# A change to a kernel

A Trainium2 kernel in Tile. Each change is traced through the code before it is run; then its result is given, and at the end why.

## The reference

~~~python
import jax, jax.numpy as jnp
from jax import lax
import numpy as np
D_MODEL = 1024
BATCH = 1
SEQ = 512
DEPTH = 2
DEC_BATCH = 8
DEC_SEQ = 1
PAST_LEN = 4096
PAGE_SIZE = 128
N_MIXERS = 2
N_HGRN = (DEPTH + 1) // 2
N_POOL = DEPTH // 2
HGRN_EXPAND = 128
HGRN_HEADS = D_MODEL // HGRN_EXPAND
HGRN_DK = HGRN_EXPAND
HGRN_DV = D_MODEL // HGRN_HEADS
HGRN_KTOT = HGRN_HEADS * HGRN_DK
HGRN_VTOT = HGRN_HEADS * HGRN_DV
HGRN_CHUNK = 32
POOL_WINDOWS = (2, 4, 8, 16)
POOL_GROUPS = len(POOL_WINDOWS)
POOL_GW = D_MODEL // POOL_GROUPS
POOL_HIST = max(POOL_WINDOWS) - 1
D_FF = 4 * D_MODEL
EPS = 1e-6
kernel_name = "hgrn2_pool_interleaved_decode_step"
def _rmsnorm(x, g):
    xf = x.astype(jnp.float32)
    y = xf * lax.rsqrt(jnp.mean(xf * xf, axis=-1, keepdims=True) + EPS) * g.astype(jnp.float32)
    return y.astype(x.dtype)
def _gated_recurrence(q, k, v, g, s0):
    B, L, H, _ = q.shape
    C = min(HGRN_CHUNK, L)
    n = -(-L // C)
    Lp = n * C
    def chunks(a):
        a = jnp.pad(a, ((0, 0), (0, Lp - L), (0, 0), (0, 0)))
        return a.reshape(B, n, C, H, a.shape[-1]).swapaxes(0, 1)
    causal = jnp.tril(jnp.ones((C, C), dtype=bool))[None, :, :, None, None]
    def step(S, blk):
        qc, kc, vc, gc = blk
        G = jnp.cumsum(gc, axis=1)
        diff = G[:, :, None] - G[:, None, :]
        decay = jnp.exp(jnp.where(causal, diff, -jnp.inf))
        A = jnp.einsum('bthd,bshd,btshd->btsh', qc, kc, decay)
        o = (jnp.einsum('btsh,bshv->bthv', A, vc)
             + jnp.einsum('bthd,bhdv->bthv', qc * jnp.exp(G), S))
        G_last = G[:, -1]
        S = (jnp.exp(G_last)[..., None] * S
             + jnp.einsum('bshd,bshv->bhdv', kc * jnp.exp(G_last[:, None] - G), vc))
        return S, o
    S, o = lax.scan(step, s0, (chunks(q), chunks(k), chunks(v), chunks(g)))
    o = o.swapaxes(0, 1).reshape(B, Lp, H, v.shape[-1])[:, :L]
    return o, S
def _hgrn2(x, s0, norm_g, w_in, lb, onorm_g, w_out):
    B, L, _ = x.shape
    u = _rmsnorm(x, norm_g)
    proj = jnp.einsum('bld,de->ble', u, w_in).astype(jnp.float32)
    q, fz, inp, og = jnp.split(proj, [HGRN_KTOT, 2 * HGRN_KTOT, 2 * HGRN_KTOT + HGRN_VTOT], axis=-1)
    q = jax.nn.silu(q) * (HGRN_DK ** -0.5)
    f = lb + (1.0 - lb) * jax.nn.sigmoid(fz)
    k = 1.0 - f
    logf = jnp.log(f)
    hd = lambda a, d: a.reshape(B, L, HGRN_HEADS, d)
    o, s_new = _gated_recurrence(hd(q, HGRN_DK), hd(k, HGRN_DK), hd(inp, HGRN_DV),
                                 hd(logf, HGRN_DK), s0.astype(jnp.float32))
    o = o * lax.rsqrt(jnp.mean(o * o, axis=-1, keepdims=True) + EPS)
    o = o.reshape(B, L, HGRN_VTOT) * onorm_g.astype(jnp.float32) * jax.nn.sigmoid(og)
    y = jnp.einsum('ble,ed->bld', o.astype(x.dtype), w_out)
    return y, s_new.astype(s0.dtype)
def _pool(x, hist, start, norm_g, w_grp, scale):
    B, L, _ = x.shape
    u = _rmsnorm(x, norm_g)
    ext = jnp.concatenate([hist.astype(jnp.float32), u.astype(jnp.float32)], axis=1)
    cs = jnp.concatenate([jnp.zeros((B, 1, D_MODEL), jnp.float32), jnp.cumsum(ext, axis=1)], axis=1)
    P = POOL_HIST
    pos = start + jnp.arange(L)
    parts = []
    for gi, w in enumerate(POOL_WINDOWS):
        sl = slice(gi * POOL_GW, (gi + 1) * POOL_GW)
        hi = cs[:, P + 1:P + 1 + L, sl]
        lo = cs[:, P + 1 - w:P + 1 - w + L, sl]
        cnt = jnp.minimum(w, pos + 1).astype(jnp.float32)[None, :, None]
        parts.append((hi - lo) / cnt)
    pooled = jnp.concatenate(parts, axis=-1)
    z = (pooled - u.astype(jnp.float32)).reshape(B, L, POOL_GROUPS, POOL_GW)
    y = jnp.einsum('blgc,gcd->blgd', z.astype(x.dtype), w_grp).reshape(B, L, D_MODEL) * scale
    return y.astype(x.dtype), ext[:, -P:].astype(hist.dtype)
def _mlp(x, norm_g, w_up, w_down):
    h = _rmsnorm(x, norm_g)
    a = jnp.square(jax.nn.relu(jnp.einsum('bld,df->blf', h, w_up)))
    return jnp.einsum('blf,fd->bld', a, w_down)
def _trunk(x, s_hgrn, hist_pool, start, lbs, params):
    (hgrn_norm, hgrn_w_in, hgrn_onorm, hgrn_w_out, pool_norm, pool_w, pool_scale,
     mlp_norm, mlp_up, mlp_down, final_norm) = params
    new_h, new_p = [], []
    for layer in range(DEPTH):
        j = layer // N_MIXERS
        if layer % N_MIXERS == 0:
            y, s = _hgrn2(x, s_hgrn[j], hgrn_norm[j], hgrn_w_in[j], lbs[j], hgrn_onorm[j], hgrn_w_out[j])
            new_h.append(s)
        else:
            y, h = _pool(x, hist_pool[j], start, pool_norm[j], pool_w[j], pool_scale[j])
            new_p.append(h)
        x = x + y
        x = x + _mlp(x, mlp_norm[layer], mlp_up[layer], mlp_down[layer])
    return _rmsnorm(x, final_norm), jnp.stack(new_h), jnp.stack(new_p)
def setup_inputs(seed: int = 0) -> dict:
    key = jax.random.key(seed)
    ks = jax.random.split(key, 20)
    nrm = lambda k, shape, s: jax.random.normal(k, shape, jnp.float32) * s
    gain = lambda k, shape: 1.0 + nrm(k, shape, 0.05)
    return {
        "x_prompt": nrm(ks[0], (BATCH, SEQ, D_MODEL), 1.0),
        "x_sample": nrm(ks[1], (DEC_BATCH, DEC_SEQ, D_MODEL), 1.0),
        "state_hgrn": nrm(ks[2], (N_HGRN, DEC_BATCH, HGRN_HEADS, HGRN_DK, HGRN_DV), 0.5),
        "state_pool": nrm(ks[3], (N_POOL, DEC_BATCH, POOL_HIST, D_MODEL), 1.0),
        "hgrn_norm": gain(ks[4], (N_HGRN, D_MODEL)),
        "hgrn_w_in": nrm(ks[5], (N_HGRN, D_MODEL, 2 * HGRN_KTOT + 2 * HGRN_VTOT), D_MODEL ** -0.5),
        "hgrn_lb": nrm(ks[6], (N_HGRN + 1, HGRN_KTOT), 0.1),
        "hgrn_onorm": gain(ks[7], (N_HGRN, HGRN_VTOT)),
        "hgrn_w_out": nrm(ks[8], (N_HGRN, HGRN_VTOT, D_MODEL), HGRN_VTOT ** -0.5),
        "pool_norm": gain(ks[9], (N_POOL, D_MODEL)),
        "pool_w": nrm(ks[10], (N_POOL, POOL_GROUPS, POOL_GW, POOL_GW), POOL_GW ** -0.5),
        "pool_scale": gain(ks[11], (N_POOL, D_MODEL)),
        "mlp_norm": gain(ks[12], (DEPTH, D_MODEL)),
        "mlp_up": nrm(ks[13], (DEPTH, D_MODEL, D_FF), D_MODEL ** -0.5),
        "mlp_down": nrm(ks[14], (DEPTH, D_FF, D_MODEL), D_FF ** -0.5),
        "final_norm": gain(ks[15], (D_MODEL,)),
    }
def reference(x_prompt, x_sample, state_hgrn, state_pool, hgrn_norm, hgrn_w_in, hgrn_lb, hgrn_onorm,
              hgrn_w_out, pool_norm, pool_w, pool_scale, mlp_norm, mlp_up, mlp_down, final_norm):
    lbs = jnp.cumsum(jax.nn.softmax(hgrn_lb.astype(jnp.float32), axis=0), axis=0)[:N_HGRN]
    params = (hgrn_norm, hgrn_w_in, hgrn_onorm, hgrn_w_out, pool_norm, pool_w, pool_scale,
              mlp_norm, mlp_up, mlp_down, final_norm)
    b = x_prompt.shape[0]
    s0 = jnp.zeros((N_HGRN, b, HGRN_HEADS, HGRN_DK, HGRN_DV), state_hgrn.dtype)
    h0 = jnp.zeros((N_POOL, b, POOL_HIST, D_MODEL), state_pool.dtype)
    y_prompt, hgrn_p, pool_p = _trunk(x_prompt, s0, h0, 0, lbs, params)
    y_sample, hgrn_s, pool_s = _trunk(x_sample, state_hgrn, state_pool, PAST_LEN, lbs, params)
    return (y_prompt, y_sample, hgrn_p, hgrn_s, pool_p, pool_s)
_drawn_inputs = setup_inputs
def setup_inputs(seed=0):
    import zlib
    import numpy as np
    out = dict(_drawn_inputs(seed))
    spreads = {}
    factors = {}
    for name, (base, spread) in spreads.items():
        noise = np.random.default_rng([zlib.crc32(name.encode()), seed]).standard_normal(out[name].shape)
        drawn = base * np.exp(spread * noise) if base else spread * noise
        out[name] = __import__('jax').numpy.asarray(drawn.astype(out[name].dtype))
    for name, factor in factors.items():
        out[name] = (out[name] * factor).astype(out[name].dtype)
    return out
~~~

## The kernel

This version passes the check below.

~~~python
from contextlib import ExitStack
import numpy as np
import concourse.bass as bass
import concourse.tile as tile
from concourse import mybir
F32 = mybir.dt.float32
F32R = mybir.dt.float32r
U8 = mybir.dt.uint8
AF = mybir.ActivationFunctionType
ALU = mybir.AluOpType
PSUM = bass.MemoryType.PSUM
P = 128
D = 1024
NT = D // P
L = 512
NB = 8
T = L + NB
HT = T // 2
H = 8
NJ = L // P
NS = NB + 1
FF = 4096
NF = FF // P
G = 8
GATED = 5
AGAIN = 3
SUMS = 2
SLOTS = 24
DEPTH = 2
STEPS, LAST_STEPS = (3, 2, 2, 1, 2, 2, 3, 2), (3, 2, 2, 1, 1, 1, 2, 1)
LATER = 4
LAST = (2, 1, 1)
HELD = 1
EARLY = 2
WARM = 14
HIST = 15
EPS = 1e-6
QS = float(P) ** -0.5
WINS = (2, 4, 8, 16)
V_HN, V_LB0, V_LB1, V_ON, V_PN, V_PS, V_M0, V_M1, V_FN = (8 * i for i in range(9))
K_ID = 0
K_INV = K_ID + P
K_END = K_INV + 4 * 16
LEVELS = (1, 4, 16)
M_LEV = {b: 384 * i for i, b in enumerate(LEVELS)}
M_END = 384 * 3
def _constants():
    n = np.zeros((P, K_END), np.float32)
    n[:, K_ID:K_ID + P] = np.eye(P)
    for i, w in enumerate(WINS):
        n[:, K_INV + 16 * i:K_INV + 16 * i + 16] = 1.0 / np.minimum(w, np.arange(16) + 1)
    m = np.zeros((P, M_END), np.float32)
    s = np.arange(P)
    for b in LEVELS:
        blk = P // (4 * b)
        one = np.zeros((P, blk, 6, b), np.float32)
        for k in range(blk):
            for i, run in enumerate((0, 1, 2, 0, 1, 0)):
                one[(s // (4 * b) == k) & (s // b % 4 == run), k, i, :] = 1
        one = one.reshape(P, 192)
        m[:, M_LEV[b]:M_LEV[b] + 384] = np.concatenate([one, one], 1)
    return n, m
def _order():
    mlp0 = 4 * H + NT
    n = 2 * G * (NF // G)
    pool = mlp0 + n
    mlp1 = pool + 2
    down = pool - NT
    out = [(i, 3 <= i < 4 * H - 2) for i in range(down + 2)]
    out += [(pool + c, None) for c in range(2)]
    out += [(i, False) for i in range(down + 2, pool)]
    out += [(i, True) for i in range(down, down + AGAIN)]
    out += [(mlp1 + m, True) for m in range(G)]
    out += [(mlp1 + m, m % 2 == 0) for m in range(G)]
    out += [(i, False) for i in range(mlp1 + G, mlp1 + n)]
    return out
class _Mix:
    def __init__(self):
        self.now = 0
        self.sides = []
        self.running = False
    def spawn(self, steps, delay=0):
        self.sides.append([self.now + delay, steps])
        if not self.running:
            self._run()
    def tick(self):
        self.now += 1
        self._run()
    def _run(self):
        self.running = True
        for side in list(self.sides):
            while side[0] <= self.now:
                try:
                    side[0] = self.now + next(side[1])
                except StopIteration:
                    self.sides.remove(side)
                    break
        self.running = False
    def drain(self):
        while self.sides:
            self.tick()
def _kernel(ctx, tc, wall, xT, vec, kst, msk, s0, hist, y_o, sp_o, ss_o, pp_o, ps_o):
    nc = tc.nc
    ctx.enter_context(tc.manual_schedule(engines={mybir.EngineType.PE}))
    cp = ctx.enter_context(tc.tile_pool(name="const", bufs=1))
    rp = ctx.enter_context(tc.tile_pool(name="raw", bufs=3))
    sp = ctx.enter_context(tc.tile_pool(name="slots", bufs=SLOTS))
    pa = ctx.enter_context(tc.tile_pool(name="pa", bufs=2, space=PSUM))
    pr = ctx.enter_context(tc.tile_pool(name="pr", bufs=4, space=PSUM))
    mix = _Mix()
    taken = [0]
    def slot(shape, name):
        taken[0] += 1
        assert taken[0] <= SLOTS, (name, taken)
        return sp.tile(shape, F32R, name=name, tag="s", bufs=SLOTS)
    def give(n):
        taken[0] -= n
    def pair(name):
        t = slot([P, 2, T], name)
        return t[:, 0, :], t[:, 1, :]
    order = _order()
    raw, ahead = [], []
    depth = [DEPTH]
    def load():
        if order:
            i, engine = order.pop(0)
            w = rp.tile([P, NT, P], F32, name="w")
            nc.sync.dma_start(w, wall[i].rearrange("p (k m) -> p k m", m=P))
            raw.append((w, engine))
    pool_w = []
    def split():
        w, engine = raw.pop(0)
        if engine is None:
            wh, wl = (pp.tile([P, NT, P], F32R, name=n, bufs=2) for n in ("poolwh", "poolwl"))
        else:
            wh, wl = slot([P, NT, P], "wh"), slot([P, NT, P], "wl")
        for k in (slice(0, NT // 2), slice(NT // 2, NT)):
            nc.scalar.copy(wh[:, k], w[:, k])
            (nc.gpsimd if engine else nc.vector).tensor_tensor(wl[:, k], w[:, k], wh[:, k], op=ALU.subtract)
        (pool_w if engine is None else ahead).append((wh, wl))
    def top_up():
        while raw and len(ahead) < depth[0] and taken[0] + 2 <= SLOTS:
            split()
        while order and len(raw) < 2:
            load()
    def weights():
        while not ahead:
            split()
        got = ahead.pop(0)
        top_up()
        return got
    def tick():
        top_up()
        mix.tick()
    vt = cp.tile([P, 72], F32, name="vt")
    kt = cp.tile([P, K_END], F32, name="kt")
    x = cp.tile([P, NT, T], F32, name="x")
    ident = kt[:, K_ID:K_ID + P]
    nc.sync.dma_start(vt, vec)
    load()
    for i in range(NT):
        nc.sync.dma_start(x[:, i, :], xT[:, i, :])
    load()
    mean_w = cp.tile([P, P], F32, name="mean_w")
    nc.vector.memset(mean_w, 1.0 / D)
    head_w = cp.tile([P, P], F32, name="head_w")
    nc.vector.memset(head_w, 1.0 / P)
    eps_t = cp.tile([P, 1], F32, name="eps_t")
    nc.vector.memset(eps_t, EPS)
    lb = cp.tile([P, 8], F32, name="lb")
    lb1 = cp.tile([P, 8], F32, name="lb1")
    lmax = cp.tile([P, 8], F32, name="lmax")
    le = cp.tile([P, 2, 8], F32, name="le")
    lsum = cp.tile([P, 8], F32, name="lsum")
    nc.vector.tensor_tensor(lmax, vt[:, V_LB0:V_LB0 + 8], vt[:, V_LB1:V_LB1 + 8], op=ALU.max)
    for i in range(2):
        nc.vector.tensor_tensor(le[:, i, :], vt[:, V_LB0 + 8 * i:V_LB0 + 8 * i + 8], lmax, op=ALU.subtract)
    nc.scalar.activation(le, le, AF.Exp)
    nc.scalar.activation(lmax[:, 0:1], eps_t, AF.Sqrt)
    nc.vector.tensor_tensor(lsum, le[:, 0, :], le[:, 1, :], op=ALU.add)
    nc.vector.reciprocal(lsum, lsum)
    nc.vector.tensor_tensor(lb, le[:, 0, :], lsum, op=ALU.mult)
    nc.vector.tensor_scalar(lb1, lb, -1.0, 1.0, op0=ALU.mult, op1=ALU.add)
    split()
    def halves(t):
        return t.rearrange("p (h n) -> p h n", h=2)
    def span(h):
        return slice(0, T) if h is None else slice(h * HT, (h + 1) * HT)
    def wide(t, h):
        return halves(t) if h is None else t[:, span(h)]
    def mm3(out, lhs, rhs, first, last):
        for n, (a, b) in enumerate(((0, 0), (0, 1), (1, 0))):
            for o, r in zip(out, rhs):
                nc.tensor.matmul(o, lhs[a], r[b], start=first and n == 0, stop=last and n == 2)
    def product(w, u, h=None):
        if h is None:
            acc = pa.tile([P, 2, 512], F32, name="acc")
            out, hs, step = [acc[:, 0, :HT], acc[:, 1, :HT]], (0, 1), 2
        else:
            acc = pr.tile([P, 512], F32, name="pr")
            out, hs, step = [acc[:, :HT]], (h,), 4
        for k in range(NT):
            mm3(out, [p[:, k, :] for p in w], [[p[:, span(i)] for p in u[k]] for i in hs], k == 0, k == NT - 1)
            if (k + 1) % step == 0:
                tick()
        return acc[:, :, :HT] if h is None else acc[:, :HT]
    def use(u, h=None):
        acc = product(weights(), u, h)
        give(2)
        return acc
    def split_norm(u, i, g, h=None):
        gc = vt[:, g + i:g + i + 1]
        s = span(h)
        nc.scalar.activation(u[0][:, s], x[:, i, s], AF.Identity, scale=gc)
        nc.vector.scalar_tensor_tensor(u[1][:, s], x[:, i, s], gc, u[0][:, s], op0=ALU.mult, op1=ALU.subtract)
    def squares(state, pool, i, h=None, sq_engine=None, add_engine=None):
        s = span(h)
        if "sum" not in state:
            state["sum"] = pool.tile([P, T], F32, name="og" if pool is hp else "sqs", bufs=1 if pool is hp else SUMS)
            state["begun"] = set()
        new = not state["begun"] & ({h, None} if h is not None else {0, 1, None})
        state["begun"].add(h)
        sq = state["sum"] if new else pool.tile([P, T], F32, name="z" if pool is hp else "sq", bufs=3 if pool is hp else 2)
        if sq_engine:
            sq_engine.tensor_tensor(sq[:, s], x[:, i, s], x[:, i, s], op=ALU.mult)
        else:
            nc.scalar.activation(sq[:, s], x[:, i, s], AF.Square)
        if not new:
            (add_engine or nc.vector).tensor_tensor(state["sum"][:, s], state["sum"][:, s], sq[:, s], op=ALU.add)
    def rstd(r, state, pool, hs=(0, 1)):
        for h in hs:
            s = span(h)
            ps = pr.tile([P, 512], F32, name="pr")
            nc.tensor.matmul(ps[:, :HT], mean_w, state["sum"][:, s], start=True, stop=True)
            t = pool.tile([P, HT], F32, name="Y" if pool is hp else "rs", bufs=5 if pool is hp else 2)
            nc.scalar.activation(t, ps[:, :HT], AF.Sqrt, bias=eps_t)
            nc.vector.reciprocal(r[:, s], t)
        yield 0
    hctx = ExitStack()
    hp = hctx.enter_context(tc.tile_pool(name="h", bufs=1))
    warm = hp.tile([P, NJ, P], F32, name="oT")[:, 0, :]
    nc.gpsimd.memset(warm, 0.0)
    ps = pr.tile([P, 512], F32, name="pr")
    for i in range(WARM):
        nc.tensor.matmul(ps[:, :P], warm, warm, start=True, stop=True)
    uin = []
    state = {}
    for i in range(NT):
        uin.append(pair("u"))
        split_norm(uin[i], i, V_HN)
    for i in range(NT):
        squares(state, hp, i, sq_engine=nc.gpsimd if i % 2 else None)
    mt = hp.tile([P, M_END], U8, name="mt")
    load()
    nc.sync.dma_start(kt, kst)
    for c in range(0, M_END, 384):
        mf = hp.tile([P, 384], F32, name="W", bufs=2)
        nc.sync.dma_start(mf, msk[:, c:c + 384])
        nc.gpsimd.tensor_copy(mt[:, c:c + 384], mf)
    v8 = hp.tile([P, H, NB], F32, name="v8")
    osm, gs8, og8, sq8 = (hp.tile([P, H, NS], F32, name=n) for n in ("osm", "gs8", "og8", "sq8"))
    A = hp.tile([P, NJ, P], F32, name="A")
    nc.gpsimd.memset(A, 0.0)
    half_w = hp.tile([P, NJ], F32, name="half_w")
    nc.gpsimd.memset(half_w, -0.5)
    on = [None] * H
    normed, came = [], []
    r1 = hp.tile([P, T], F32, name="r1")
    first = []
    def project():
        acc = first.pop(0) if first else [use(uin)]
        z = hp.tile([P, T], F32, name="z", bufs=3)
        for h, a in zip((None,) if len(acc) == 1 else (0, 1), acc):
            nc.vector.tensor_tensor(wide(z, h), a, wide(r1, h), op=ALU.mult)
        return z
    def gate_key(h, c):
        fz = project()
        sg = hp.tile([P, T], F32, name="sg", bufs=2)
        nc.scalar.activation(sg, fz, AF.Sigmoid)
        f = hp.tile([P, T], F32, name="f")
        nc.vector.tensor_scalar(f, sg, lb1[:, h:h + 1], lb[:, h:h + 1], op0=ALU.mult, op1=ALU.add)
        k = hp.tile([P, T], F32, name="k")
        nc.vector.tensor_scalar(k, f, -1.0, 1.0, op0=ALU.mult, op1=ALU.add)
        c.update(f=f, k=k, Y=[k], R=[f])
        for b in LEVELS:
            n = L // b
            R = c["R"][-1]
            R2 = hp.tile([P, n // 2], F32, name=f"R{2 * b}")
            R4 = hp.tile([P, n // 4], F32, name=f"R{4 * b}", bufs=2)
            Y2 = hp.tile([P, L], F32, name="Y", bufs=5)
            nc.vector.tensor_tensor(R2, R[:, 0:n:2], R[:, 1:n:2], op=ALU.mult)
            decay(Y2, c["Y"][-1], R, b, 0)
            decay(Y2, Y2, R2, 2 * b, 0)
            nc.vector.tensor_tensor(R4, R2[:, 0::2], R2[:, 1::2], op=ALU.mult)
            c["Y"].append(Y2)
            c["R"].append(R4)
        R = c["R"][-1]
        Y2 = hp.tile([P, L], F32, name="Y", bufs=5)
        decay(Y2, c["Y"][-1], R, 64, 0)
        c["Y"].append(Y2)
        c["R128"] = hp.tile([P, NJ], F32, name="R128", bufs=2)
        nc.vector.tensor_tensor(c["R128"], R[:, 0::2], R[:, 1::2], op=ALU.mult)
    def runs(t, b, s=2):
        return t[:, :L].rearrange("p (k s b) -> p k s b", s=s, b=b)
    def times(out, a, R):
        nc.vector.tensor_tensor(out, a, R.unsqueeze(len(out.shape) - 1).broadcast_to(out.shape), op=ALU.mult)
    def decay(out, X, R, b, side):
        a, o = runs(X, b), runs(out, b)
        times(o[:, :, side, :], a[:, :, side, :], R[:, 1 - side:L // b:2])
        if X is not out:
            nc.scalar.copy(o[:, :, 1 - side, :], a[:, :, 1 - side, :])
    def query(c):
        qz = project()
        qg = hp.tile([P, T], F32, name="sg", bufs=2)
        nc.scalar.activation(qg, qz, AF.Sigmoid)
        q = c["q"] = hp.tile([P, 1 + T], F32, name="q", bufs=2)
        nc.gpsimd.memset(q[:, 0:1], 0.0)
        nc.vector.scalar_tensor_tensor(q[:, 1:], qz, QS, qg, op0=ALU.mult, op1=ALU.mult)
        c["X"], c["W"] = [q], []
        for lev in range(2):
            moving(c, lev)
    def moving(c, lev):
        b = LEVELS[lev]
        n = L // b
        R = c["R"][lev][:, :n].rearrange("p (k s) -> p k s", s=4)
        X = runs(c["X"][-1], b, 4)
        W = hp.tile([P, n // 4, 6, b], F32, name="W", bufs=2)
        X4 = hp.tile([P, L], F32, name="X", bufs=4)
        Xo = runs(X4, b, 4)
        nc.scalar.copy(W[:, :, 0:3, :], X[:, :, 1:4, :])
        times(W[:, :, 4, :], X[:, :, 3, :], R[:, :, 2])
        times(W[:, :, 3::2, :], W[:, :, 1::3, :], R[:, :, 1:2].broadcast_to([P, n // 4, 2]))
        nc.scalar.copy(Xo[:, :, 0, :], X[:, :, 0, :])
        times(Xo[:, :, 1, :], X[:, :, 1, :], R[:, :, 0])
        times(Xo[:, :, 2:4, :], W[:, :, 3::2, :], R[:, :, 0:1].broadcast_to([P, n // 4, 2]))
        c["X"].append(X4)
        c["W"].append(W)
    def level(c, lev):
        b = LEVELS[lev]
        Y = c["Y"][lev]
        Wf = c["W"][lev].rearrange("p k s b -> p (k s b)")
        Av = A.rearrange("p j (k s b) -> p (j k) s b", s=4, b=b)
        kk = L // b // 8
        mv = mt[:, M_LEV[b]:M_LEV[b] + 384].rearrange("p (k s b) -> p k s b", s=6, b=b)
        for jj in range(2):
            ps = pr.tile([P, 512], F32, name="pr")
            for j in range(2):
                t0 = jj * 2 + j
                nc.tensor.matmul(ps[:, j * 192:(j + 1) * 192], Y[:, t0 * P:(t0 + 1) * P], Wf[:, t0 * 192:(t0 + 1) * 192], start=True, stop=True)
            pv = ps[:, :384].rearrange("p (k s b) -> p k s b", s=6, b=b)
            s = 0
            for d in range(1, 4):
                n = 4 - d
                nc.vector.copy_predicated(
                    Av[:, jj * kk:(jj + 1) * kk, d:4, :].rearrange("p k s b -> p k (s b)"),
                    mv[:, :, s:s + n, :].rearrange("p k s b -> p k (s b)"),
                    pv[:, :, s:s + n, :].rearrange("p k s b -> p k (s b)"))
                s += n
    outs, gates = {}, {}
    def recurrence(h, c):
        d = STEPS if h < H - 1 else LAST_STEPS
        yield d[0]
        level(c, 0)
        moving(c, 2)
        X128 = hp.tile([P, L], F32, name="X", bufs=4)
        decay(X128, c["X"][-1], c["R"][-1], 64, 1)
        yield d[1]
        level(c, 1)
        yield d[2]
        level(c, 2)
        yield d[3]
        v = c["v"]
        vps = pr.tile([P, NJ, P], F32, name="pr")
        for j in range(NJ):
            nc.tensor.transpose(vps[:, j, :], v[:, j * P:(j + 1) * P], ident)
        vT = hp.tile([P, NJ, P], F32, name="vT")
        nc.scalar.copy(vT, vps)
        kps = pr.tile([P, NJ, P], F32, name="pr")
        for j in range(NJ):
            nc.tensor.transpose(kps[:, j, :], c["Y"][-1][:, j * P:(j + 1) * P], ident)
        kT = hp.tile([P, NJ, P], F32, name="kT")
        nc.scalar.copy(kT, kps)
        yield d[4]
        ups = pr.tile([P, NJ, P], F32, name="pr")
        for j in range(NJ):
            nc.tensor.matmul(ups[:, j, :], kT[:, j, :], vT[:, j, :], start=True, stop=True)
        S = hp.tile([P, NJ, P], F32, name="S")
        nc.scalar.copy(S[:, 0, :], ups[:, 0, :])
        for j in range(1, NJ):
            nc.vector.scalar_tensor_tensor(S[:, j, :], S[:, j - 1, :], c["R128"][:, j:j + 1], ups[:, j, :], op0=ALU.mult, op1=ALU.add)
        nc.sync.dma_start(sp_o[:, h, :], S[:, NJ - 1, :])
        ps = pr.tile([P, 512], F32, name="pr")
        X, Y = c["X"][3], c["Y"][3]
        for j in range(NJ):
            nc.tensor.matmul(ps[:64, j * 64:(j + 1) * 64], Y[:, j * P:j * P + 64], X[:, j * P + 64:(j + 1) * P], start=True, stop=True)
        nc.scalar.copy(A[:64, :, 64:], ps[:64, :256].rearrange("p (j t) -> p j t", t=64))
        yield d[5]
        ops = pr.tile([P, NJ, P], F32, name="pr")
        for j in range(NJ):
            nc.tensor.matmul(ops[:, j, :], A[:, j, :], vT[:, j, :], start=True, stop=j == 0)
            if j:
                nc.tensor.matmul(ops[:, j, :], X128[:, j * P:(j + 1) * P], S[:, j - 1, :], start=False, stop=True)
        late_ps = pr.tile([P, 512], F32, name="pr")
        nc.tensor.matmul(late_ps[:, 0:1], S[:, NJ - 1, :], c["q"][:, L:L + 1], start=True, stop=True)
        ss = hp.tile([P, NJ], F32, name="ss", bufs=2)
        oT = hp.tile([P, NJ, P], F32, name="oT")
        for j in range(NJ):
            nc.scalar.activation(oT[:, j, :], ops[:, j, :], AF.Square, accum_out=ss[:, j:j + 1])
        ms = hp.tile([P, NJ], F32, name="ms", bufs=2)
        nc.gpsimd.tensor_scalar(ms, ss, 1.0 / P, EPS, op0=ALU.mult, op1=ALU.add)
        rs = hp.tile([P, NJ], F32, name="rs4", bufs=2)
        nc.gpsimd.tensor_tensor(rs, ms, half_w, op=ALU.pow)
        yield d[6]
        nc.vector.tensor_copy(osm[:, h, 0:1], late_ps[:, 0:1])
        came.append(h)
        if len(came) == 2 * H:
            mix.spawn(late())
        nc.vector.tensor_tensor(oT, ops, rs.unsqueeze(2).broadcast_to([P, NJ, P]), op=ALU.mult)
        yield d[7]
        ps = pr.tile([P, NJ, P], F32, name="pr")
        for j in range(NJ):
            nc.tensor.transpose(ps[:, j, :], oT[:, j, :], ident)
        o = hp.tile([P, L], F32, name="o", bufs=1)
        nc.scalar.copy(o, ps.rearrange("p j t -> p (j t)"))
        outs[h] = o
        gated(h)
    def samples(h, c):
        NH = NB // 2
        engine = [nc.gpsimd, nc.gpsimd if h < H - 1 else nc.vector]
        st = [hp.tile([P, NH, P], F32, name="st", bufs=2) for _ in range(2)]
        for a in range(2):
            nc.sync.dma_start(st[a], s0[:, h, a * NH:(a + 1) * NH])
        fkq = hp.tile([P, 3, NB], F32, name="fkq")
        for n, t in enumerate((c["f"][:, L:], c["k"][:, L:], c["q"][:, L + 1:])):
            nc.gpsimd.tensor_copy(fkq[:, n, :], t)
        yield 2
        ps = pr.tile([P, 512], F32, name="pr")
        nc.tensor.transpose(ps[:3 * NB, :P], fkq.rearrange("p n b -> p (n b)"), ident)
        rows = hp.tile([3 * NB, P], F32, name="rows")
        nc.scalar.copy(rows, ps[:3 * NB, :P])
        dr = tc.dram_tile([3 * NB, P], F32, name=f"rows{h}")
        nc.sync.dma_start(dr, rows)
        def spread(n, a):
            t = hp.tile([P, NH, P], F32, name="bc", bufs=4)
            b = n * NB + a * NH
            nc.sync.dma_start(t, dr[b:b + NH, :].unsqueeze(0).broadcast_to([P, NH, P]))
            return t
        tf, tk = ([spread(n, a) for a in range(2)] for n in range(2))
        tq = []
        last = h == H - 1
        yield 3
        nc.gpsimd.tensor_copy(v8[:, h, :], c["v"][:, L:])
        for a in range(2):
            engine[a].tensor_tensor(st[a], st[a], tf[a], op=ALU.mult)
            tq.append(spread(2, a))
            yield 0 if last else 1
        yield LAST[0] if last else 0
        for a in range(2):
            vb = v8[:, h, a * NH:(a + 1) * NH].unsqueeze(2).broadcast_to([P, NH, P])
            engine[a].tensor_tensor(tk[a], tk[a], vb, op=ALU.mult)
            engine[a].tensor_tensor(st[a], st[a], tk[a], op=ALU.add)
            nc.sync.dma_start(ss_o[:, h, a * NH:(a + 1) * NH], st[a])
            yield 0 if last else 2
        yield LAST[1] if last else 0
        for a in range(2):
            engine[a].tensor_tensor(tq[a], tq[a], st[a], op=ALU.mult)
            yield 0 if last else 1
        yield LAST[2] if last else LATER
        for a in range(2):
            nc.vector.reduce_sum(osm[:, h, 1 + a * NH:1 + (a + 1) * NH], tq[a], axis=mybir.AxisListType.X)
        came.append(h)
        if len(came) == 2 * H:
            mix.spawn(late())
    def late():
        nc.vector.tensor_tensor(sq8, osm, osm, op=ALU.mult)
        yield 1
        n = H * NS
        ps = pr.tile([P, 512], F32, name="pr")
        nc.tensor.matmul(ps[:n, 0:1], sq8.rearrange("p h n -> p (h n)"), head_w[:, 0:1], start=True, stop=True)
        nr = hp.tile([n, 1], F32, name="nr")
        nc.vector.tensor_scalar(nr, ps[:n, 0:1], EPS, None, op0=ALU.add)
        nc.gpsimd.tensor_tensor(nr, nr, half_w[:n, 0:1], op=ALU.pow)
        yield 2
        nd = hp.tile([n, n], F32, name="nd")
        nc.vector.tensor_scalar(nd, ident[:n, :n], nr, float(P), op0=ALU.mult, op1=ALU.mult)
        nps = pr.tile([P, H, NS], F32, name="pr")
        nc.tensor.matmul(nps.rearrange("p h n -> p (h n)"), head_w[:n, :], nd, start=True, stop=True)
        nc.vector.tensor_tensor(og8, osm, nps, op=ALU.mult)
        normed.append(True)
        late_out(range(H))
    def late_out(hs):
        hs = [h for h in hs if normed and on[h]]
        for h in hs:
            nc.vector.tensor_tensor(og8[:, h, :], og8[:, h, :], gs8[:, h, :], op=ALU.mult)
        for h in hs:
            nc.scalar.copy(on[h][0][:, L - 1:], og8[:, h, :])
        for h in hs:
            nc.vector.tensor_tensor(on[h][1][:, L - 1:], og8[:, h, :], on[h][0][:, L - 1:], op=ALU.subtract)
    def gate(h):
        gz = project()
        gs = hp.tile([P, T], F32, name="gs")
        nc.scalar.activation(gs, gz, AF.Sigmoid)
        nc.vector.tensor_scalar(gs8[:, h, :], gs[:, L - 1:], vt[:, V_ON + h:V_ON + h + 1], None, op0=ALU.mult)
        gates[h] = gs
        gated(h)
    def gated(h):
        if h in gates and h in outs:
            og = hp.tile([P, T], F32, name="og")
            s = slice(0, L - 1)
            nc.vector.scalar_tensor_tensor(og[:, s], outs[h][:, 1:], vt[:, V_ON + h:V_ON + h + 1], gates[h][:, s], op0=ALU.mult, op1=ALU.mult)
            on[h] = pair("on")
            nc.scalar.copy(on[h][0][:, s], og[:, s])
            nc.vector.tensor_tensor(on[h][1][:, s], og[:, s], on[h][0][:, s], op=ALU.subtract)
            late_out([h])
    mix.spawn(rstd(r1, state, hp), 9)
    first = [[use(uin)], [use(uin)]]
    w = weights()
    first.append([product(w, uin, h) for h in range(2)])
    give(2)
    for h in range(H):
        if h == HELD:
            held = ExitStack()
            held.enter_context(tc.manual_schedule(engines={mybir.EngineType.PE, mybir.EngineType.DVE}))
        c = {}
        gate_key(h, c)
        query(c)
        mix.spawn(recurrence(h, c))
        mix.spawn(samples(h, c), 1)
        c["v"] = project()
        if h < GATED:
            gate(h)
    for h in range(GATED, H):
        gate(h)
    mix.drain()
    held.close()
    give(NT)
    hctx.close()
    np_ = ctx.enter_context(tc.tile_pool(name="norm", bufs=1))
    def new_r():
        return np_.tile([P, T], F32, name="r2", bufs=2)
    u = []
    state = {}
    early = [weights() for _ in range(EARLY)]
    for h in range(2):
        for m, w in enumerate(early):
            nc.vector.tensor_tensor(x[:, m, span(h)], x[:, m, span(h)], product(w, on, h), op=ALU.add)
    give(2 * EARLY)
    for m in range(NT):
        if m >= EARLY:
            acc = use(on)
            nc.vector.tensor_tensor(halves(x[:, m, :]), halves(x[:, m, :]), acc, op=ALU.add)
        u.append(pair("u"))
        split_norm(u[m], m, V_M0)
        squares(state, np_, m)
    give(H)
    r = new_r()
    mix.spawn(rstd(r, state, np_), 3)
    mp = ctx.enter_context(tc.tile_pool(name="m", bufs=2))
    def mlp(u, r, after, full, start=None):
        for g in range(NF // G):
            a = []
            def up_part(m, h):
                acc = use(u, h)
                def rest():
                    s = span(h)
                    if len(a) == m:
                        a.append(pair("a"))
                    t = mp.tile([P, T], F32, name="t")
                    nc.vector.scalar_tensor_tensor(wide(t, h), acc, 0.0, wide(r, h), op0=ALU.max, op1=ALU.mult)
                    t2 = mp.tile([P, T], F32, name="t2")
                    nc.scalar.activation(t2[:, s], t[:, s], AF.Square)
                    nc.scalar.copy(a[m][0][:, s], t2[:, s])
                    nc.vector.tensor_tensor(a[m][1][:, s], t2[:, s], a[m][0][:, s], op=ALU.subtract)
                return rest
            def down_part(m, w, h):
                acc = product(w, a, h)
                xs = wide(x[:, m, :], h)
                nc.vector.tensor_tensor(xs, xs, acc, op=ALU.add)
            if g == 0 and start:
                start(up_part)
            else:
                for m in range(G):
                    up_part(m, None)()
            last = g == NF // G - 1
            if last:
                give(NT)
            for m in range(full if last else NT):
                down_part(m, weights(), None)
                give(2)
                if last:
                    after(m, None)
            if last:
                kept = {}
                for m in range(full, NT):
                    w = weights()
                    down_part(m, w, 0)
                    if m < AGAIN:
                        give(2)
                    else:
                        kept[m] = w
                    after(m, 0)
                depth[0] = 1
                for m in [*range(AGAIN, NT), *range(full, AGAIN)]:
                    down_part(m, kept[m] if m in kept else weights(), 1)
                    give(2)
                    after(m, 1)
                    if m == NT - 1:
                        depth[0] = DEPTH
            give(G)
    pp = ctx.enter_context(tc.tile_pool(name="pool", bufs=1))
    E = HIST + HT
    ht = pp.tile([P, NT, HIST, NB], F32, name="ht")
    nc.sync.dma_start(ht, hist)
    pe = pp.tile([P, NT, HIST + T], F32, name="pe")
    nc.gpsimd.memset(pe[:, :, :HIST], 0.0)
    ph = pp.tile([P, NT, NB], F32, name="ph")
    hsum = pp.tile([P, NT, NB], F32, name="hsum")
    for gi, w in enumerate(WINS):
        nc.vector.reduce_sum(hsum[:, 2 * gi:2 * gi + 2], ht[:, 2 * gi:2 * gi + 2, HIST - w + 1:, :].rearrange("p t j b -> p t b j"), axis=mybir.AxisListType.X)
    r_p = new_r()
    state_p, state_m, state_f = {}, {}, {}
    u1, zs = [], {}
    def unpooled(i, h):
        zh = pp.tile([P, HT + NB], F32R, name="zh", bufs=4)
        zl = pp.tile([P, HT + NB], F32R, name="zl", bufs=4)
        gc = vt[:, V_PN + i:V_PN + i + 1]
        nc.scalar.activation(zh[:, :HT], x[:, i, span(h)], AF.Identity, scale=gc)
        nc.vector.scalar_tensor_tensor(zl[:, :HT], x[:, i, span(h)], gc, zh[:, :HT], op0=ALU.mult, op1=ALU.subtract)
        if h == 1:
            nc.scalar.copy(zh[:, HT:], hsum[:, i, :])
            nc.vector.tensor_tensor(zl[:, HT:], hsum[:, i, :], zh[:, HT:], op=ALU.subtract)
        zs[i, h] = zh, zl
    def mapped(gi, h):
        n = HT + NB * h
        w = pool_w[gi // 2]
        acc = pa.tile([P, 2, 512], F32, name="acc")
        for m in range(2):
            for k in range(2):
                c = gi % 2 * 4 + m * 2 + k
                mm3([acc[:, m, :n]], [p[:, c, :] for p in w], [[p[:, :n] for p in zs[2 * gi + k, h]]], k == 0, k == 1)
        for m in range(2):
            i = 2 * gi + m
            sc = vt[:, V_PS + i:V_PS + i + 1]
            nc.scalar.activation(pe[:, i, HIST + h * HT:HIST + (h + 1) * HT], acc[:, m, :HT], AF.Identity, scale=sc)
            if h == 1:
                nc.scalar.activation(ph[:, i, :], acc[:, m, HT:n], AF.Identity, scale=sc)
        yield 0
    def windows(gi, h, n):
        w = WINS[gi]
        ii = slice(2 * gi, 2 * gi + 2)
        pg = pe[:, ii, h * HT:h * HT + E]
        xg = x[:, ii, span(h)]
        (nc.vector if h else nc.gpsimd).tensor_tensor(pg[:, :, HIST:], pg[:, :, HIST:], r_p[:, span(h)].unsqueeze(1).broadcast_to([P, 2, HT]), op=ALU.mult)
        nc.gpsimd.tensor_tensor(xg, xg, pg[:, :, HIST:], op=ALU.subtract)
        hi = E if h == 0 else HIST + L - HT
        s, d, b = pg, 1, HIST - (w - 1)
        while d < w:
            b += d
            s2 = pp.tile([P, 2, E], F32, name="s", bufs=3)
            nc.vector.tensor_tensor(s2[:, :, b:hi], s[:, :, b:hi], s[:, :, b - d:hi - d], op=ALU.add)
            s, d = s2, 2 * d
        c = w if h == 0 else 0
        nc.vector.scalar_tensor_tensor(xg[:, :, c:hi - HIST], s[:, :, HIST + c:hi], 1.0 / w, xg[:, :, c:hi - HIST], op0=ALU.mult, op1=ALU.add)
        t = pp.tile([P, 2, 16], F32, name="few", bufs=2)
        if h == 0:
            inv = kt[:, K_INV + 16 * gi:K_INV + 16 * gi + w].unsqueeze(1).broadcast_to([P, 2, w])
            nc.vector.tensor_tensor(t[:, :, :w], s[:, :, HIST:HIST + w], inv, op=ALU.mult)
            nc.vector.tensor_tensor(xg[:, :, :w], xg[:, :, :w], t[:, :, :w], op=ALU.add)
        else:
            nc.vector.tensor_tensor(t[:, :, :NB], pg[:, :, hi:], ph[:, ii, :], op=ALU.add)
            nc.vector.scalar_tensor_tensor(xg[:, :, L - HT:], t[:, :, :NB], 1.0 / w, xg[:, :, L - HT:], op0=ALU.mult, op1=ALU.add)
        for i in (2 * gi, 2 * gi + 1):
            if h == 0:
                u1.append(pair("u"))
            split_norm(u1[i], i, V_M1, h)
            squares(state_m, np_, i, h, add_engine=nc.gpsimd if h == 0 or n < 2 else nc.vector)
    def pool_states():
        n = HIST + NB
        tok = pp.tile([P, NT, n], F32, name="tok")
        nc.gpsimd.tensor_tensor(tok, x[:, :, L - HIST:], r_p[:, L - HIST:].unsqueeze(1).broadcast_to([P, NT, n]), op=ALU.mult)
        nc.gpsimd.tensor_tensor(tok, tok, vt[:, V_PN:V_PN + NT].unsqueeze(2).broadcast_to([P, NT, n]), op=ALU.mult)
        nc.sync.dma_start(pp_o, tok[:, :, :HIST])
        nc.sync.dma_start(ps_o[:, :, :HIST - 1, :], ht[:, :, 1:, :])
        nc.sync.dma_start(ps_o[:, :, HIST - 1, :], tok[:, :, HIST:])
    def pool_half(h):
        yield from rstd(r_p, state_p, np_, (h,))
        if h == 1:
            pool_states()
        for n, gi in enumerate((0, 1, 2, 3) if h == 0 else (2, 3, 0, 1)):
            yield 1 if n == 0 else 2
            windows(gi, h, n)
        if h == 0:
            r_m.append(new_r())
        mix.spawn(rstd(r_m[0], state_m, np_, (h,)), 2 if h == 0 else 10)
    done = [set(), set()]
    def after_mlp0(m, h):
        squares(state_p, np_, m, h, add_engine=nc.gpsimd)
        unpooled(m, h)
        done[h].add(m)
        if m ^ 1 in done[h]:
            mix.spawn(mapped(m // 2, h), 4)
        if len(done[h]) == NT:
            mix.spawn(pool_half(h), 3)
    r_m = []
    mlp(u, r, after_mlp0, 0)
    def start(up_part):
        for h in range(2):
            rest = None
            for m in range(G):
                after = up_part(m, h)
                if rest:
                    rest()
                rest = after
            rest()
    r_f = new_r()
    def final(h):
        yield from rstd(r_f, state_f, np_, (h,))
        for i in range(NT):
            if h == 0:
                yield 1
            y = pe[:, i, h * HT:(h + 1) * HT]
            engine = nc.gpsimd if h == 1 and i % 3 == 2 else nc.vector
            engine.tensor_tensor(y, y, r_f[:, span(h)], op=ALU.mult)
            if i % 2:
                nc.sync.dma_start(y_o[:, i - 1:i + 1, span(h)], pe[:, i - 1:i + 1, h * HT:(h + 1) * HT])
    def after_mlp1(m, h):
        squares(state_f, np_, m, h)
        s = span(h)
        nc.scalar.activation(pe[:, m, s], x[:, m, s], AF.Identity, scale=vt[:, V_FN + m:V_FN + m + 1])
        if m == NT - 1:
            mix.spawn(final(h), 3 if h == 0 else 0)
    mlp(u1, r_m[0], after_mlp1, AGAIN, start)
    mix.drain()
def _chunks(w_in, w_out, up, down, pool):
    out = []
    def cols(w, c):
        return w[:, c * P:(c + 1) * P].reshape(-1, P, P).transpose(1, 0, 2)
    for h in range(H):
        for part in (1, 0, 2):
            out.append(cols(w_in, part * H + h))
        if h < GATED:
            out.append(cols(w_in, 3 * H + h))
    for h in range(GATED, H):
        out.append(cols(w_in, 3 * H + h))
    for m in range(NT):
        out.append(cols(w_out, m))
    for layer in range(2):
        for g in range(NF // G):
            for m in range(G):
                out.append(cols(up[layer], g * G + m))
            for m in range(NT):
                out.append(cols(down[layer][g * G * P:(g + 1) * G * P], m))
        if layer == 0:
            t = pool.reshape(4, 2, P, 2, P).transpose(0, 3, 1, 2, 4).reshape(2, 8, P, P)
            out += [c.transpose(1, 0, 2) for c in t]
    return np.stack([c.reshape(P, D) for c in out])
def _columns(v):
    return np.asarray(v).reshape(-1, NT, P).transpose(2, 0, 1).reshape(P, -1)
def kernel(x_prompt, x_sample, state_hgrn, state_pool, hgrn_norm, hgrn_w_in, hgrn_lb, hgrn_onorm,
           hgrn_w_out, pool_norm, pool_w, pool_scale, mlp_norm, mlp_up, mlp_down, final_norm):
    import concourse.bacc as bacc
    from concourse.bass_utils import run_bass_kernel_spmd
    a = np.asarray
    x = np.concatenate([a(x_prompt)[0], a(x_sample)[:, 0]], 0)
    kst, msk = _constants()
    ins = {
        "wall": _chunks(a(hgrn_w_in)[0], a(hgrn_w_out)[0], a(mlp_up), a(mlp_down), a(pool_w)[0]),
        "xT": x.T.reshape(NT, P, T).transpose(1, 0, 2),
        "vec": np.concatenate([_columns(v) for v in (hgrn_norm, hgrn_lb, hgrn_onorm, pool_norm, pool_scale, mlp_norm, final_norm)], 1),
        "kst": kst,
        "msk": msk,
        "s0": a(state_hgrn)[0].transpose(3, 1, 0, 2),
        "hist": a(state_pool)[0].transpose(2, 1, 0).reshape(NT, P, HIST, NB).transpose(1, 0, 2, 3),
    }
    outs = {
        "y_o": (P, NT, T),
        "sp_o": (P, H, P),
        "ss_o": (P, H, NB, P),
        "pp_o": (P, NT, HIST),
        "ps_o": (P, NT, HIST, NB),
    }
    nc = bacc.Bacc("TRN2", target_bir_lowering=False, num_devices=1)
    ins = {n: np.ascontiguousarray(v) for n, v in ins.items()}
    args = [nc.dram_tensor(n, v.shape, mybir.dt.from_np(v.dtype), kind="ExternalInput").ap() for n, v in ins.items()]
    args += [nc.dram_tensor(n, s, F32, kind="ExternalOutput").ap() for n, s in outs.items()]
    with tile.TileContext(nc, schedule_with_timeline_sim=True) as tc:
        with ExitStack() as ctx:
            _kernel(ctx, tc, *args)
    got = run_bass_kernel_spmd(nc, [ins], core_ids=[0]).results[0]
    y = got["y_o"].transpose(1, 0, 2).reshape(D, T).T
    sp = got["sp_o"].transpose(1, 0, 2)[None, None]
    ss = got["ss_o"].transpose(2, 1, 3, 0)[None]
    pp = got["pp_o"].transpose(2, 1, 0).reshape(1, 1, HIST, D)
    ps = got["ps_o"].transpose(3, 2, 1, 0).reshape(1, NB, HIST, D)
    return tuple(np.ascontiguousarray(v) for v in (y[None, :L], y[L:, None], sp, ss, pp, ps))
~~~

## The check

Each version is built for the chip and then run in the instruction-level simulator with its race detector on. The run must end, and the outputs must be finite and agree with the reference within bounds. A version can fail by a data race, a semaphore race, a deadlock, NaN or inf, wrong values, a read of memory that it has not written, or a refusal by the build. The simulator fills memory that was never written with NaN and refuses most reads of bytes that still belong to an earlier tile. Tile gives a tile its slot at its first write; tiles of one tag take their slots in the order in which the code first writes them, while other ready work may be reordered; a deadlock over slots is found when the kernel is built. The race detector takes semaphore waits and drains, with what follows from them, as order. Queue order serves between TensorE's matmuls and transposes, except in the row-tile case below; on another engine it does not order a compute instruction's write after an earlier compute instruction's read, whatever the distance. It also counts as data races, when nothing orders them, two engines on one PSUM bank and 32-partition quadrant, reads included; two matmuls from different row tiles of one tiling mode into one bank and quadrant; and two Pool instructions in which different Q7 cores both read or both write the same 16 partitions, the cores being counted from each operand's start partition. A wait on an engine's compute instruction covers its earlier compute instructions. Most reads of SBUF or PSUM bytes last written under another tensor's name are refused, padding included.

## Change 1, to the kernel above

~~~diff
--- before.py
+++ after.py
@@ -134,9 +134,14 @@
             wh, wl = (pp.tile([P, NT, P], F32R, name=n, bufs=2) for n in ("poolwh", "poolwl"))
         else:
             wh, wl = slot([P, NT, P], "wh"), slot([P, NT, P], "wl")
-        for k in (slice(0, NT // 2), slice(NT // 2, NT)):
+        ks = slice(0, NT // 2), slice(NT // 2, NT)
+        def low(wait):
+            for k in ks:
+                yield wait
+                (nc.gpsimd if engine else nc.vector).tensor_tensor(wl[:, k], w[:, k], wh[:, k], op=ALU.subtract)
+        for k in ks:
             nc.scalar.copy(wh[:, k], w[:, k])
-            (nc.gpsimd if engine else nc.vector).tensor_tensor(wl[:, k], w[:, k], wh[:, k], op=ALU.subtract)
+        mix.spawn(low(1 if mix.now > 16 and not engine and mix.now < 230 else 0))
         (pool_w if engine is None else ahead).append((wh, wl))
     def top_up():
         while raw and len(ahead) < depth[0] and taken[0] + 2 <= SLOTS:
@@ -264,7 +269,7 @@
     half_w = hp.tile([P, NJ], F32, name="half_w")
     nc.gpsimd.memset(half_w, -0.5)
     on = [None] * H
-    normed, came = [], []
+    normed, came, whole = [], [], set()
     r1 = hp.tile([P, T], F32, name="r1")
     first = []
     def project():
@@ -489,7 +494,8 @@
         normed.append(True)
         late_out(range(H))
     def late_out(hs):
-        hs = [h for h in hs if normed and on[h]]
+        hs = [h for h in hs if normed and on[h] and h not in whole]
+        whole.update(hs)
         for h in hs:
             nc.vector.tensor_tensor(og8[:, h, :], og8[:, h, :], gs8[:, h, :], op=ALU.mult)
         for h in hs:
@@ -500,18 +506,24 @@
         gz = project()
         gs = hp.tile([P, T], F32, name="gs")
         nc.scalar.activation(gs, gz, AF.Sigmoid)
-        nc.vector.tensor_scalar(gs8[:, h, :], gs[:, L - 1:], vt[:, V_ON + h:V_ON + h + 1], None, op0=ALU.mult)
-        gates[h] = gs
-        gated(h)
+        def rest():
+            yield 1
+            nc.vector.tensor_scalar(gs8[:, h, :], gs[:, L - 1:], vt[:, V_ON + h:V_ON + h + 1], None, op0=ALU.mult)
+            gates[h] = gs
+            gated(h)
+        mix.spawn(rest())
     def gated(h):
         if h in gates and h in outs:
-            og = hp.tile([P, T], F32, name="og")
-            s = slice(0, L - 1)
-            nc.vector.scalar_tensor_tensor(og[:, s], outs[h][:, 1:], vt[:, V_ON + h:V_ON + h + 1], gates[h][:, s], op0=ALU.mult, op1=ALU.mult)
-            on[h] = pair("on")
-            nc.scalar.copy(on[h][0][:, s], og[:, s])
-            nc.vector.tensor_tensor(on[h][1][:, s], og[:, s], on[h][0][:, s], op=ALU.subtract)
-            late_out([h])
+            mix.spawn(output(h))
+    def output(h):
+        og = hp.tile([P, T], F32, name="og")
+        s = slice(0, L - 1)
+        nc.vector.scalar_tensor_tensor(og[:, s], outs[h][:, 1:], vt[:, V_ON + h:V_ON + h + 1], gates[h][:, s], op0=ALU.mult, op1=ALU.mult)
+        on[h] = pair("on")
+        nc.scalar.copy(on[h][0][:, s], og[:, s])
+        yield 1
+        nc.vector.tensor_tensor(on[h][1][:, s], og[:, s], on[h][0][:, s], op=ALU.subtract)
+        late_out([h])
     mix.spawn(rstd(r1, state, hp), 9)
     first = [[use(uin)], [use(uin)]]
     w = weights()
~~~

### Trace

**Step 1. The hunks.**
- `split()`: both halves of `wh` are copied first. The subtractions into `wl` (tag "s", 24 slots) move into generator `low`, spawned with wait 1 when `16 < mix.now < 230` and `engine` is false or None, otherwise 0.
- `whole = set()` is added, and `late_out` skips heads already in it.
- `gate`: the `gs8` write, `gates[h] = gs` and `gated(h)` move one tick later into `rest()`.
- `gated` spawns `output(h)`, which writes `og` and `on[h][0]`, yields 1, then writes `on[h][1]` and calls `late_out([h])`. Tags touched include "gs", "og", "o" (one buffer each) and "s". No shape changes.

**Step 2. Is `low` complete with wait 0?** `spawn` calls `_run` unless it is already running. `split` is reached from `top_up` and `weights`, and once directly in the setup, and no generator calls any of them. The loop `while side[0] <= self.now` therefore takes both yields of 0 and the StopIteration at once, so both subtractions are emitted inside `split`. The pool weights (engine None) are chunks 104 and 105, loaded after chunk 97. At four ticks per chunk that is near tick 390, above 230, so they take wait 0. This also covers the `depth[0] = 1` stretch, where `ahead` may run empty.

**Step 3. With wait 1, can a matmul be emitted before `wl` is written?** A split at tick n writes half 0 at n+1 and half 1 at n+2. If `ahead` were empty in `weights()`, `product` would read `wl[:, 0]` at once. The slots decide whether that happens.
- Chunks 3 to 29 have engine True. Chunk 30 is split when 28 is popped, at tick 112; chunk 31 at 116, 32 at 120 and 33 at 124.
- At the end of HGRN: `uin` 8, `on` up to 8, in use 2, ahead 4, which is 22 of 24.
- Output projection: at m=2, 8 on + 2 u + 4 ahead + 2 in use = 16; at m=7 it is 21.
- First MLP group: u 8, a 8, ahead 4, in use 2, which is 22.

`taken[0] + 2 <= SLOTS` thus never stops a needed split before tick 230. `ahead` holds two, and each item is split one whole product (four ticks) before it is popped.

**Step 4. The double pop in `early`.** After the drain, near tick 131, `early` takes chunks 32 and 33, and 34 and 35 are split at the same tick. Chunk 33 got its low part at 125 and 126. The four half products give 8 ticks before 34 is popped, and 34 and 35 are written in the first two.

Raw tiles: 34 and 35 still await `low` while 36 and 37 are loaded, four against `bufs=3`. The load of 37 must wait for the first `low`, emitted over the next two ticks. Nothing emitted before that `low` reads 37, since `ahead` already holds two. The transfer only starts late.

**Step 5. `gs`, `og` and `o` for heads 0 to 4.** Let t be the tick at which recurrence h is spawned. `STEPS` sums to 17, so `outs[h]` comes at t+17. `gate(h)` ends at t+8 and `rest` runs at t+9. `gated` at t+17 spawns while `_run` is running, so `output` starts at t+18 and ends at t+19. The next `gs` is written at t+24 and the next `o` at t+33. For head 0, t=12 and its gate ends at 16: `rest` at 17, `output` at 30 and 31, and the next `gs` at 32. Every single buffer has its last read emitted before its next write.

**Step 6. Heads 5 to 7, with tick 88 as zero.** Recurrences start at 0, 12 and 24. `outs` come at 17, 29 and 37 (`LAST_STEPS` sums to 13). Gates end at 32, 36 and 40; `rest` runs at 33, 37 and 41; `output` starts at 34, 38 and 42. The `gs` writes at 36 and 40 follow the reads at 34 and 38.

`o` does overlap. `o(6)` is emitted at 29, while `o(5)` is read at 34 (32 before the change). `o(7)` is emitted at 37, while `o(6)` is read at 38. Could this lock?

The copy into `o(6)` is on ACT, whose order is not manual, and it holds one "pr" bank. Until 34, recurrence 7 uses pairs of "pr" tiles: level 1 at 29, level 2 at 31, `vps` and `kps` at 32, `ups` and `ps` at 33, `ops` and `late_ps` at 34. Slots come from a free pool, so three circulate beside the held one. `ops` and `late_ps` plus the held bank are three of four. No DVE instruction emitted before `output(5)` needs `o(6)`, so the ordered DVE and PE streams reach it. For `o(7)`, only one `late` bank is added before tick 38. No cycle closes.

**Step 7. `late` and `whole`.** `came` reaches 16 at tick 36, inside a running `_run`. The following `mix.spawn(rest())` from the main code runs `late` already at 36, so its steps fall at 36, 37 and 39. All of `osm` is written by then. At 39 `late_out(range(H))` sees `on[6]`, set at 38, although its `[1]` main columns are subtracted only later in that same tick.

Is head 6 then scaled twice? `whole.update(hs)` makes the later call skip it. The tail columns `L - 1:` and the main columns `:L - 1` are disjoint, so the order between them does not matter. Head 7 has no `on` yet; `output(7)` calls `late_out([7])` at 43 with `normed` set. `gs8[:, h, :]` is always written before `gates[h]`, hence before `on[h]` exists. `gated` fires once per head, when the second of its two conditions arrives.

**Step 8. Does anything outlive its pool?** `mix.drain()` stands before `held.close()`, `give(NT)` and `hctx.close()`, and it loops until `sides` is empty. `rest(7)` and both parts of `output(7)` are emitted there. The output matmuls are emitted after that, with all columns of `on` written.

**Step 9. Operands, space, closures.** Engines and operands of every moved instruction are unchanged, and no tile is added. `low` captures the locals of its own `split` call, so `w`, `wh` and `wl` are not rebound. Actual live "s" tiles never exceed `taken`, since a delayed first write only shortens a life, and first writes stay in code order. The semaphores are Tile's.

**Step 10. Weighing.** The riskiest new access is the matmul read of a delayed `wl`, closed by `len(ahead) < depth[0]` with at most 22 slots taken. Second is the longer hold of a "pr" bank behind `o(6)`, closed by four banks and the free ACT order. The arithmetic is the same, so a pass is forecast.

Verdict before the run: it passes the check (chance of passing: 88 in 100).

### Result

The version passed the check.

## Why change 1 passed

A near version gave wrong values:

~~~text
output 0 (1, 512, 1024): relative error 3.228e-03 (under 2e-2 is asked for); farthest at (0, 511, 939): 0.6631139516830444 for 0.34858277440071106
output 1 (8, 1, 1024): relative error 7.098e-02 (under 2e-2 is asked for); farthest at (4, 0, 571): -0.9645932912826538 for -1.2610419988632202
output 2 (1, 1, 8, 128, 128): relative error 3.534e-06 (under 2e-2 is asked for); farthest at (0, 0, 7, 17, 38): -0.8680101037025452 for -0.8680192828178406
output 3 (1, 8, 8, 128, 128): relative error 1.138e-06 (under 2e-2 is asked for); farthest at (0, 2, 2, 83, 114): 0.11329180002212524 for 0.11328480392694473
[cut]
~~~

From that version to this one:

~~~diff
--- before.py
+++ after.py
@@ -270,5 +270,5 @@
     nc.gpsimd.memset(half_w, -0.5)
     on = [None] * H
-    normed, came = [], []
+    normed, came, whole = [], [], set()
     r1 = hp.tile([P, T], F32, name="r1")
     first = []
@@ -495,5 +495,6 @@
         late_out(range(H))
     def late_out(hs):
-        hs = [h for h in hs if normed and on[h]]
+        hs = [h for h in hs if normed and on[h] and h not in whole]
+        whole.update(hs)
         for h in hs:
             nc.vector.tensor_tensor(og8[:, h, :], og8[:, h, :], gs8[:, h, :], op=ALU.mult)
~~~

The easiest place to break is the last heads' tail columns. `output(h)` sets `on[h]`, yields 1, then calls `late_out([h])`. With tick 88 as zero, the sixteenth `came` falls at tick 36. `late` is resumed in that tick by `mix.spawn(rest())`, then at 37 and 39. `output(6)` sets `on[6]` at 38 and resumes at 39, after `late` in the list of sides. So `late_out(range(H))` takes head 6 first and `late_out([6])` follows. Since `og8[:, h, :]` is multiplied by `gs8[:, h, :]` in place, the second call would apply the gate and gain twice. `h not in whole` and `whole.update(hs)` make it skip.

The near version lacks exactly those parts. Its message fits: output 1, the samples, is off by 7.098e-02, and output 0 is farthest off at token 511. Those are the columns `L - 1:` that `late_out` writes. The printed state outputs 2 and 3, which do not depend on it, agree. Head 6 is the likely one, since the message names no head.

The rule comes from the code: an in-place scaling must run once per head. The earlier kernel had no yield between setting `on[h]` and `late_out([h])`, so `late` could not come between them.

On a chip. No chip run of this version is shown, and a pass in the simulator leaves that open.

The trace in hindsight. The forecast was right. Step 7 decided it: it found `late` at 39 inside head 6's yield and closed it with `whole`.

Step 3 is false in "split one whole product (four ticks) before it is popped". Chunk 30 is split at 112 and popped at 120: two products, eight ticks, so the margin is larger.

Step 5 is false for some heads it covers. "the next `o` at t+33" is t+29 for head 0 (12 to 41), and "the next `gs` is written at t+24" is t+48 for head 4 (72 to 120). Both reads still come first.

Step 10 is false in naming "the matmul read of a delayed `wl`" as riskiest; the near run points to head 6's second scaling. The pass settles the doubts over `wl`, raw tiles and `o`.

To carry over. When a yield is put between setting a readiness flag and the in-place update that it permits, list every other caller that tests the flag, work out the tick of each, and check that the update runs once per item.
